# A change to a kernel

A Trainium2 kernel in Tile. Each change is traced through the code before it is run; then its result is given, and at the end why.

## The inputs

From the reference program:

~~~python
D_MODEL = 1024
BATCH = 1
SEQ = 256
DEPTH = 2
CTX_LEN = 256
GRID_W = 64
N_MOD = 9
D_FF = 2816
EPS = 1e-6
A_HEADS = 4
A_HEAD_DIM = 128
A_WIDTH = A_HEADS * A_HEAD_DIM
MLSTM_CHUNK = 128
CONV_W = 3
B_GROUPS = 4
B_GROUP_DIM = 128
B_WIDTH = B_GROUPS * B_GROUP_DIM
SGU_CHUNK = 128
EVEN_IN = 4 * A_WIDTH + 4 * A_HEADS + 2 * B_WIDTH
EVEN_MIX = A_WIDTH + B_WIDTH
C_HEADS = 16
C_KV_HEADS = 4
C_GROUP = C_HEADS // C_KV_HEADS
C_HEAD_DIM = 64
WINDOW = 128
ATTN_BLOCK = 128
ODD_QKV = (C_HEADS + 2 * C_KV_HEADS) * C_HEAD_DIM
ROPE_BASE = 10000.0
N_EVEN = (DEPTH + 1) // 2
N_ODD = DEPTH // 2
kernel_name = 'hybrid_mlstm_sgu_swa_dit_block'
f32 = jnp.float32
_drawn_inputs = setup_inputs
def setup_inputs(seed: int = 0) -> dict:
    key = jax.random.key(seed)
    ks = jax.random.split(key, 20)
    D = D_MODEL
    def nrm(k, shape, scale):
        return jax.random.normal(k, shape, jnp.float32) * scale
    is_forget = jnp.array([0.0, 1.0, 0.0, 1.0], jnp.float32)[:, None]
    forget_lin = jnp.linspace(3.0, 6.0, A_HEADS, dtype=jnp.float32)[None, :]
    return {
        'x': nrm(ks[0], (BATCH, SEQ, D), 1.0),
        'c': nrm(ks[1], (BATCH, D), 1.0),
        'ctx': nrm(ks[2], (BATCH, CTX_LEN, D), 1.0),
        'c_ctx': nrm(ks[3], (D,), 1.0),
        'ada_w': nrm(ks[4], (DEPTH, D, N_MOD * D), 0.5 * D ** -0.5),
        'ada_b': nrm(ks[5], (DEPTH, N_MOD * D), 0.02),
        'ffn_w_in': nrm(ks[6], (DEPTH, 2, D, 2 * D_FF), D ** -0.5),
        'ffn_w_out': nrm(ks[7], (DEPTH, 2, D_FF, D), D_FF ** -0.5),
        'even_w_in': nrm(ks[8], (N_EVEN, D, EVEN_IN), D ** -0.5),
        'even_w_out': nrm(ks[9], (N_EVEN, EVEN_MIX, D), EVEN_MIX ** -0.5),
        'mlstm_conv': nrm(ks[10], (N_EVEN, CONV_W, 2 * A_WIDTH), CONV_W ** -0.5),
        'mlstm_gate_b': is_forget * forget_lin + nrm(ks[11], (N_EVEN, 4, A_HEADS), 0.1),
        'mlstm_norm': 1.0 + nrm(ks[12], (N_EVEN, A_HEADS, A_HEAD_DIM), 0.05),
        'sgu_norm': 1.0 + nrm(ks[13], (N_EVEN, B_WIDTH), 0.05),
        'sgu_ws': nrm(ks[14], (N_EVEN, B_GROUPS, SGU_CHUNK, SGU_CHUNK), SGU_CHUNK ** -0.5),
        'sgu_b': 1.0 + nrm(ks[15], (N_EVEN, B_GROUPS, SGU_CHUNK), 0.1),
        'odd_w_qkv': nrm(ks[16], (N_ODD, D, ODD_QKV), D ** -0.5),
        'odd_w_out': nrm(ks[17], (N_ODD, C_HEADS * C_HEAD_DIM, D), (C_HEADS * C_HEAD_DIM) ** -0.5),
        'attn_sink': nrm(ks[18], (N_ODD, C_HEADS), 0.5),
        'final_norm': 1.0 + nrm(ks[19], (D,), 0.05),
    }
def setup_inputs(seed=0):
    import zlib
    import numpy as np
    out = dict(_drawn_inputs(seed))
    spreads = {}
    factors = {'mlstm_norm': 8.0, 'sgu_norm': 7.518, 'sgu_b': 3.764, 'attn_sink': 40.877}
    for name, (base, spread) in spreads.items():
        noise = np.random.default_rng([zlib.crc32(name.encode()), seed]).standard_normal(out[name].shape)
        drawn = base * np.exp(spread * noise) if base else spread * noise
        out[name] = __import__('jax').numpy.asarray(drawn.astype(out[name].dtype))
    for name, factor in factors.items():
        out[name] = (out[name] * factor).astype(out[name].dtype)
    return out
~~~

## The kernel

This version passes the check below. Parts that the changes do not touch are left out, as marked.

~~~python
from contextlib import ExitStack
import numpy as np
import concourse.bass as bass
import concourse.tile as tile
from concourse import mybir
from concourse._compat import with_exitstack
F32 = mybir.dt.float32
F32R = mybir.dt.float32r
BF16 = mybir.dt.bfloat16
AF = mybir.ActivationFunctionType
ALU = mybir.AluOpType
AX = mybir.AxisListType
# ... lines 13 to 15 left out
EPS = 1e-6
KT = 8
# ... lines 18 to 34 left out
    def start(tag):
        units.extend(("st", tag, j) for j in range(4))
# ... lines 37 to 88 left out
ADA = make_ada()
def make_groups():
    items = []
    for n, (mode, pos, _, _, _, width) in enumerate(ADA):
        for p in range(width // 256):
            at = {"s": -10 + n, "t": pos + 3.5, "b": pos + 3.5}[mode]
            items.append((at, "a", (n, p)))
    for j in range(4):
        items.append((-9 + 2 * j + 0.5, "u", [j]))
    for i in range(4, len(UNITS), 2):
        items.append((i, "u", list(range(i, min(i + 2, len(UNITS))))))
    items.sort(key=lambda t: t[0])
    groups = []
    off = 0
    for _, k, v in items:
        cols = 2048 if k == "a" else sum(unit_cols(UNITS[i]) for i in v)
        groups.append((k, v, cols, off))
# ... lines 106 to 108 left out
NEXT = {t: INDEX["st", n, 0] + 3.5 if n else len(UNITS) for t, n in
        (("f00", "e"), ("f01", "f10"), ("f10", "o"), ("f11", None))}
LAST = [max(v) if k == "u" else ADA[v[0]][1] for k, v, _, _ in GROUPS]
C_ID, C_FOLD, C_N = 0, 128, 256
L_MF, L_MB, L_COS, L_SIN, L_SWP, L_N = 0, 128, 256, 512, 768, 896
S_C, S_AB, S_GB, S_CV, S_SB, S_SK, S_FN, S_N = 0, 16, 160, 161, 185, 189, 205, 213
M_WS, M_SG, M_MN, M_N = 0, 512, 1024, 1536
class Trunk:
    def __init__(self, ctx, tc, a):
        self.tc, self.nc, self.a, self.ctx = tc, tc.nc, a, ctx
        self.V, self.S, self.G, self.M = tc.nc.vector, tc.nc.scalar, tc.nc.gpsimd, tc.nc.tensor
        self.cp = ctx.enter_context(tc.tile_pool(name="cp", bufs=1))
        self.ring = ctx.enter_context(tc.tile_pool(name="ring", bufs=RING))
        self.tp = ctx.enter_context(tc.tile_pool(name="tp", bufs=5))
        self.pp = ctx.enter_context(tc.tile_pool(name="pp", bufs=8, space=PSUM))
        self.dma_ptr = 0
        self.left = [len(v) if k == "u" else 1 for k, v, _, _ in GROUPS]
        self.raw = {}
        self.slot = {}
        self.live = [0, 0]
# ... lines 129 to 131 left out
        for g, (k, v, _, _) in enumerate(GROUPS):
# ... lines 133 to 141 left out
        self.done_ptr = 0
        self.w = {}
        self.ada_ptr = 0
        self.folds = []
        self.posts = []
        self.ticks = 0
# ... lines 148 to 153 stand in the diff
        return self.tp.tile([128, cols], F32, tag="s", name=name, bufs=8)
    def bank(self, name="bank"):
        return self.pp.tile([128, 512], F32, tag="p", name=name)
    def pump(self):
        while self.dma_ptr < len(GROUPS):
            g = self.dma_ptr
# ... lines 160 to 169 left out
            t = pool.tile([128, 2048], F32, tag=tag, name=tag, bufs=n)
            src = self.a["w"][off:off + cols * 128].rearrange("(p c) -> p c", p=128)
            self.nc.sync.dma_start(t[:, :cols], src)
            self.raw[g] = t
            self.dma_ptr += 1
    def used(self, g):
        self.left[g] -= 1
        if not self.left[g]:
            self.raw.pop(g)
            self.live[self.slot.pop(g)] -= 1
        self.pump()
    def widen(self, tag):
        self.extra = self.xs.enter_context(self.tc.tile_pool(name="x" + tag, bufs=1))
        self.limit = NEXT[tag]
        self.pump()
    def narrow(self):
        if self.extra is None:
            return
        while self.live[1]:
# ... lines 189 to 192 left out
    def prep_lo(self):
        if self.half is None:
            return
        i, src, n, g = self.half
        self.half = None
        hi, lo = self.w[i]
        self.V.tensor_tensor(lo[:, :n], src, hi[:, :n].bitcast(F32), ALU.subtract)
        self.used(g)
    def prep(self):
# ... lines 202 to 210 left out
        src = self.raw[g][:, c:c + n]
        hi = self.ring.tile([128, 1024], F32R, tag="wh", name="wh")
        lo = self.ring.tile([128, 1024], F32R, tag="wl", name="wl")
        self.S.copy(hi[:, :n], src)
# ... lines 215 to 217 left out
        self.half = (i, src, n, g)
        return True
    def weight(self, u):
        i = INDEX[u]
        while self.prep_ptr <= i:
# ... lines 223 to 226 left out
    def done(self, u, ahead=True):
        i = INDEX[u]
        assert i == self.done_ptr, (u, i, self.done_ptr)
        self.w.pop(i)
        self.done_ptr += 1
        n = 0
        while ahead and self.prep_ptr < self.done_ptr + RING and n < 2 and self.prep():
            n += 1
    def tick(self):
        self.ticks += 1
        while self.folds and self.folds[0][0] + self.lag <= self.ticks:
# ... lines 238 to 241 left out
            if mode == "t" and pos < self.done_ptr:
                self.ada()
    def fill(self):
        if self.ada_ptr < len(ADA):
            mode, pos = ADA[self.ada_ptr][:2]
            if mode == "b" and pos == self.done_ptr:
# ... lines 248 to 258 stand in the diff
        _, _, l, j, c0, w = ADA[n]
        ps = self.bank("pada")
        for r in range(w // 256):
            g = self.where["a", n, r][0]
            while g not in self.raw:
                assert self.prep_ptr < self.done_ptr + RING and self.prep()
# ... lines 265 to 272 left out
        self.posts.append((l, j, c0, w, ps))
    def post(self):
        while self.posts and len(self.folds) < 2:
            l, j, c0, w, ps = self.posts.pop(0)
            t0 = self.tmp("ada0")
            self.S.copy(t0[:, 0:w], ps[:, 0:w])
            t1 = self.tp.tile([128, 512], F32, tag="ada1", name="ada1", bufs=2)
            self.V.transpose(t1[:, 0:w], t0[:, 0:w])
            self.folds.append((self.ticks, l, j, c0, w, t1))
    def settle(self):
        while self.posts or self.folds:
            self.post()
            self.fold()
    def fold(self, most=9):
        for _ in range(min(most, len(self.folds))):
            _, l, j, c0, w, t1 = self.folds.pop(0)
            ps = self.bank("pfold")
            self.M.matmul(ps[:, 0:w // 16], lhsT=self.C[:, C_FOLD:C_FOLD + 128],
                          rhs=t1[:, 0:w].rearrange("p (c s) -> p c s", s=32)[:, :, 0:2], start=True, stop=True)
            v = ps[:, 0:w // 16].rearrange("p (t q s) -> p q t s", q=4, s=2)
            mod = self.MOD[l, j]
            ks = slice(c0 // 128, (c0 + w) // 128)
            for q in range(4):
                r = slice(32 * q, 32 * q + 32)
                self.V.scalar_tensor_tensor(
                    mod[r, ks, :], v[r, q], 0.5 if j in (2, 8) else 1.0,
                    self.AB[r, l, j, ks].unsqueeze(2).to_broadcast([32, w // 128, 2]),
                    ALU.mult, ALU.add)
    def mm3(self, ps, wh, wl, xh, xl, start, stop):
        self.M.matmul(ps, lhsT=wh, rhs=xh, start=start, stop=False)
        self.M.matmul(ps, lhsT=wh, rhs=xl, start=False, stop=False)
        self.M.matmul(ps, lhsT=wl, rhs=xh, start=False, stop=stop)
    def unit(self, u, ps, lo, hi, kn=KT, src=None):
        wh, wl = self.weight(u)
        xh, xl = src or (self.NH, self.NL)
        for kt in range(kn):
            c = slice(128 * kt, 128 * kt + 128)
# ... lines 310 to 317 stand in the diff
            emit(*range(2 if first else KT))
            if first:
                for _ in range(2):
                    self.ada()
            self.post()
        for n, kt in enumerate(order):
            wh, wl = self.weight(("st", tag, n // 2))
            cs = [slice(512 * (n % 2) + 128 * i, 512 * (n % 2) + 128 * i + 128) for i in range(4)]
            for i, (lo, hi) in enumerate(spans):
                ps = pss[i][:, 0:hi - lo]
                if n:
                    self.mm3(ps, wh[:, cs[i]], wl[:, cs[i]], xh[:, kt, lo:hi], xl[:, kt, lo:hi], False, n == KT - 1)
                else:
                    self.M.matmul(ps, lhsT=wh[:, cs[i]], rhs=xh[:, kt, lo:hi], start=True, stop=False)
                    self.M.matmul(ps, lhsT=wl[:, cs[i]], rhs=xh[:, kt, lo:hi], start=False, stop=False)
                if mid and n:
                    mid(n, i)
            if n == 0:
                for i, (lo, hi) in enumerate(spans):
                    self.M.matmul(pss[i][:, 0:hi - lo], lhsT=wh[:, cs[i]], rhs=xl[:, kt, lo:hi], start=False, stop=False)
                    if mid:
# ... lines 339 to 347 stand in the diff
        self.SM = cp.tile([128, S_N], F32, name="SM")
        self.C = cp.tile([128, C_N], F32, name="C")
        self.H = cp.tile([128, KT, 512], F32, name="H")
        self.NH = cp.tile([128, KT, 512], F32R, name="NH")
        self.NL = cp.tile([128, KT, 512], F32R, name="NL")
        self.SS = cp.tile([128, 512], F32, name="SS")
        self.SC = cp.tile([128, KT, 32], F32, name="SC")
        self.ONE = cp.tile([128, 128], F32, name="ONE")
        self.NHF = cp.tile([128, 4], F32, name="NHF")
# ... lines 357 to 360 left out
        nc.sync.dma_start(self.SM, a["small"])
# ... lines 362 to 367 left out
        V.memset(self.NHF, -0.5)
        V.memset(self.SC, 0.0)
        S.activation(self.SC[:, :, 0:2], self.SM[:, S_C:S_C + 16].rearrange("p (k s) -> p k s", s=2), AF.Silu)
        self.AB = self.SM[:, S_AB:S_AB + 144].rearrange("p (l j t) -> p l j t", l=2, j=9)
        V.tensor_scalar(self.AB[:, :, 1::3, :], self.AB[:, :, 1::3, :], 1.0, None, ALU.add)
# ... lines 373 to 378 left out
    def masks(self):
        t = self.tmp("mk")
        self.G.dma_start(t[:, 0:256], self.a["late"][:, L_MF:L_MF + 256])
        self.G.tensor_copy(self.MKB, t[:, 0:256].rearrange("p (d s) -> p d s", d=2))
    def sumsq(self, m, c0):
        x = self.H[:, m, c0:512]
        t = self.SS if m == 0 else self.tmp("sq")
        self.S.activation(t[:, c0:512], x, AF.Square)
        self.SQ = t
    def sumsq_add(self, m, c0):
        if m > 1:
            self.V.tensor_tensor(self.SS[:, c0:512], self.SS[:, c0:512], self.SQ[:, c0:512], ALU.add)
    def rstd(self, c0):
        V, M = self.V, self.M
        t0 = c0 // 128
        self.settle()
        ms = self.small("ms")
        for src in (self.SS, self.SQ):
            if src is self.SQ:
                self.fill()
            ps = self.bank("pss")
            for t in range(t0, 4):
                M.matmul(ps[:, t:t + 1], lhsT=src[:, 128 * t:128 * t + 128], rhs=self.ONE[:, 0:1], start=True, stop=True)
            if src is self.SS:
                V.tensor_scalar(ms[:, t0:4], ps[:, t0:4], 1.0 / D, EPS, ALU.mult, ALU.add)
            else:
                V.scalar_tensor_tensor(ms[:, t0:4], ps[:, t0:4], 1.0 / D, ms[:, t0:4], ALU.mult, ALU.add)
        r = self.small("r")
        self.G.tensor_tensor(r[:, t0:4], ms[:, t0:4], self.NHF[:, t0:4], ALU.pow)
        self.fill()
        if not self.done_ptr:
            for _ in range(2):
# ... lines 411 to 417 left out
    def norm(self, l, js, jc, c0):
        R = self.rstd(c0)
        sh, sc = self.MOD[l, js], self.MOD[l, jc]
        V, S = self.V, self.S
        w = slice(c0, 512)
        def emit(*ks):
# ... lines 424 to 447 left out
    def ffn(self, l, i, c0, js, jc, jg):
        V, S = self.V, self.S
        gate = self.MOD[l, jg]
        emit = self.norm(l, js, jc, c0)
        self.lag = 1
        mid = None
        if (l, i) == (0, 0):
# ... lines 455 to 459 left out
            self.weight(("st", "f00", 0))
            def mid(kt, x):
                if kt % 2 == 0 and kt < 6 and x == 3:
                    self.fold()
                    self.weight(("st", "f00", kt // 2 + 1))
                    emit(kt + 2, kt + 3)
# ... lines 466 to 471 left out
        with self.tc.tile_pool(name=f"ffn{l}{i}", bufs=1) as fp:
# ... lines 473 to 475 left out
            ready = dict(zip(STARTS[tag][0], self.start(tag, emit, [(c0, 512)] * 4, mid=mid, first=mid is not None)))
            if mid:
                self.masks()
            def proj(u):
                if u in ready:
                    return ready[u]
                ps = self.bank()
# ... lines 483 to 487 left out
            for p, (fa, fb) in enumerate(PARTS):
                for f in range(fa, fb):
                    ug, uu = ("wi", l, i, 0, f), ("wi", l, i, 1, f)
                    pg = proj(ug)
                    sg = self.tmp("sg")
# ... lines 493 to 495 left out
                    hd = self.tmp("hd")
# ... lines 497 to 502 left out
                for m in range(8):
                    u = ("wo", l, i, p, m)
                    ps = self.bank()
                    self.unit(u, ps[:, 0:n], 0, n, kn=fb - fa, src=(HH, HL))
# ... lines 507 to 514 left out
    def even(self):
        nc, V, S, G, M = self.nc, self.V, self.S, self.G, self.M
        emit = self.norm(0, 3, 4, 0)
        self.narrow()
        self.lag = 3
        with self.tc.tile_pool(name="ev", bufs=1) as ep:
            MX = ep.tile([128, M_N], F32, name="MX")
            G.dma_start(MX, self.a["mix"])
# ... lines 523 to 529 stand in the diff
            COL = {k: ep.tile([128, 4, 36], F32, name="col" + k) for k in "AXWI"}
            DEC = ep.tile([128, 2, 4, 4], F32, name="DEC")
            CV = self.SM[:, S_CV:S_CV + 24].rearrange("p (i w) -> p i w", w=3)
# ... lines 533 to 539 stand in the diff
                for t, b in ((IG, 0), (Z, 64)):
                    S.activation(t[0:4], ps[b:b + 4], AF.Identity, bias=gb[b:b + 4])
                    src = ps[b + 32:b + 36].rearrange("p (s t) -> p s t", s=2)[:, :, ::-1]
                    S.activation(t[32:36].rearrange("p (s t) -> p s t", s=2), src, AF.Identity, bias=gb[b + 32:b + 36])
                return IG, Z
            def rows(IG, Z):
                r = slice(0, 36)
                st = {}
                def natural(dst, fn):
                    fn(dst[0:32], slice(0, 32), lambda x: x)
                    fn(dst[32:36].rearrange("p (s t) -> p s t", s=2)[:, :, ::-1], slice(32, 36),
                       lambda x: x.rearrange("p (s t) -> p s t", s=2))
                def chunked(dst, c, fn):
                    n = (c // 2) * 2 + 1 - c % 2
# ... lines 554 to 560 stand in the diff
                    V.scalar_tensor_tensor(Z[r], Z[r], 0.0, e[r], ALU.min, ALU.subtract)
                    b = ep.tile([128, 512], F32, tag="E", name="rb", bufs=2)
                    for c in range(4):
                        q = slice(128 * c, 128 * c + 128)
                        V.tensor_tensor_scan(b[r, q], self.ONE[r, 0:128], Z[r, q], 0.0, ALU.mult, ALU.add)
                    A = ep.tile([128, 512], F32, tag="E", name="rA", bufs=2)
                    V.tensor_tensor(A[r], IG[r], b[r], ALU.subtract)
                    u = ep.tile([128, 512], F32, tag="ktk", name="ru")
                    MP = self.small("MP")
                    DL = self.small("DL")
                    V.memset(MP[r, 0:1], 0.0)
                    for c in range(4):
                        q = slice(128 * c, 128 * c + 128)
                        last = slice(128 * c + 127, 128 * c + 128)
                        V.tensor_tensor_scan(u[r, q], self.ONE[r, 0:128], A[r, q], 0.0 if c == 0 else MP[r, c:c + 1], ALU.mult, ALU.max)
                        V.tensor_tensor(DL[r, c:c + 1], MP[r, c:c + 1], u[r, last], ALU.subtract)
                        if c < 3:
                            V.tensor_tensor(MP[r, c + 1:c + 2], b[r, last], u[r, last], ALU.add)
# ... lines 579 to 585 stand in the diff
                        last = slice(128 * c + 127, 128 * c + 128)
                        chunked(WA, c, lambda o, p, q: V.tensor_scalar(o, A[p, q], u[p, last], None, ALU.subtract))
                        chunked(IR, c, lambda o, p, q: V.tensor_scalar(o, u[p, q], -1.0, MP[p, c:c + 1], ALU.mult, ALU.add))
                    DR = self.small("DR", 32)
                    idv = self.ID[r, 0:64].rearrange("p (d x) -> p d x", d=2)[:, :, 0:4]
                    drv = DR[r].rearrange("p (d h c) -> p d h c", d=2, h=4)
                    for c in range(4):
                        V.tensor_scalar(drv[:, :, :, c], idv, st["DL"][r, c:c + 1], None, ALU.mult)
                    st.update(AN=AN, XM=XM, WA=WA, IR=IR, DR=DR)
                def columns():
                    for pair, fns in ((("AN", "XM"), ("A", "X")), (("WA", "IR"), ("W", "I"))):
                        ps = self.bank("pcol")
                        for n, k in enumerate(pair):
                            for c in range(4):
                                o = 144 * n + 36 * c
                                M.transpose(ps[:, o:o + 36], st[k][r, 128 * c:128 * c + 128], self.ID[r, 0:36])
                        if "W" in fns:
                            M.matmul(ps[:, 288:320], lhsT=self.ONE[r, 0:128], rhs=st["DR"][r, 0:32], start=True, stop=True)
                            S.activation(DEC, ps[:, 288:320].rearrange("p (d h c) -> p d h c", d=2, h=4), AF.Exp)
                        for n, k in enumerate(fns):
                            S.activation(COL[k], ps[:, 144 * n:144 * n + 144].rearrange("p (c x) -> p c x", c=4),
                                         AF.Copy if k == "A" else AF.Exp)
                    nat = self.tmp("nat")
                    u = st["u"]
                    natural(nat, lambda o, p, w: V.tensor_scalar(o, w(u[p]), -1.0, None, ALU.mult))
                    S.copy(NUH, nat[r])
                    V.tensor_tensor(NUL, nat[r], NUH.bitcast(F32), ALU.subtract)
# ... lines 613 to 633 stand in the diff
                        q = slice(128 * c, 128 * c + 128)
                        M.matmul(pS[:, q], lhsT=K[:, q], rhs=Q[:, q], start=True, stop=True)
                    for c in range(4):
                        q = slice(128 * c, 128 * c + 128)
                        M.transpose(pT[:, q], K[:, q], self.ID)
                    KTK = st["K"] = ep.tile([128, 512], F32, tag="ktk", name="ktk")
                    S.copy(KTK, pT)
                def weights():
                    kw = st["kw"] = ep.tile([128, 2, 3, 128], F32, tag="kw", name="kw")
                    for d in range(2):
                        r = 32 * d + h
                        OH = st["OH", d] = ep.tile([36, 128], F32R, tag="oh", name="oh", bufs=2)
                        V.tensor_scalar(OH, self.ONE[0:36], self.ID[0:36, r:r + 1], None, ALU.mult)
                        for p in range(3):
                            c = chunks[d][p]
                            V.tensor_scalar(kw[:, d, p], st["K"][:, 128 * c:128 * c + 128], COL["W"][:, c, r:r + 1], C0, ALU.mult, ALU.mult)
                def decay(d):
                    r = 32 * d + h
                    OH = st["OH", d]
                    pN = self.bank("pN")
                    M.matmul(pN, lhsT=OH, rhs=NUH, start=True, stop=False, skip_group_check=True)
                    M.matmul(pN, lhsT=OH, rhs=NUL, start=False, stop=False, skip_group_check=True)
                    M.matmul(pN, lhsT=self.IDB, rhs=self.MKB[:, d].unsqueeze(1).to_broadcast([128, 4, 128]), start=False, stop=True, skip_group_check=True)
                    pC = self.bank("pC")
                    for p in range(3):
                        M.matmul(pC[:, 129 * p:129 * p + 129], lhsT=st["kw"][:, d, p], rhs=V1[:, chunks[d][p], h], start=True, stop=True)
                    E = st["E", d] = ep.tile([128, 512], F32, tag="E", name="E", bufs=2)
                    for c in range(4):
                        q = slice(128 * c, 128 * c + 128)
                        S.activation(E[:, q], pN[:, q], AF.Exp, bias=COL["A"][:, c, r:r + 1])
                    CS = st["C", d] = ep.tile([128, 3, 129], F32, tag="CS", name="CS", bufs=2)
# ... lines 665 to 677 stand in the diff
                            c = chunk[p]
                            M.matmul(ps[:, 129 * n:129 * n + 129], lhsT=E[:, 128 * c:128 * c + 128], rhs=V1[:, c, h], start=True, stop=True)
                            if p:
                                M.matmul(pb[:, 129 * n:129 * n + 129], lhsT=Q[:, 128 * c:128 * c + 128], rhs=CS[:, p - 1], start=True, stop=True)
                        for n, p in enumerate(part):
# ... lines 683 to 742 stand in the diff
                    M.transpose(ps[:, 128 * i:128 * i + 128], src[:, 128 * i:128 * i + 128], self.ID)
                q = slice(128 * t, 128 * t + 128)
                pv = ps.rearrange("p (k t) -> p k t", k=4)
                S.copy(self.NH[:, k0:k0 + 4, q], pv)
                V.tensor_tensor(self.NL[:, k0:k0 + 4, q], pv, self.NH[:, k0:k0 + 4, q].bitcast(F32), ALU.subtract)
            def proj(u):
                ps = self.bank()
                self.unit(u, ps, 0, 512)
                return ps
            def token_major(c0, evac, order=(0, 1, 2, 3)):
                us = [("et", c0, j) for j in range(4)]
                for t in range(4):
                    ps = self.bank()
                    q = slice(128 * t, 128 * t + 128)
                    for n, j in enumerate(order):
                        wh, wl = self.weight(us[j])
                        for x in range(2):
                            k = 2 * j + x
                            c = slice(512 * x, 512 * x + 512)
# ... lines 762 to 766 left out
                        self.sub()
                    evac(t, ps)
                    if t == 3 and order[0]:
                        for u in us:
                            self.done(u)
                    self.tick()
            def nop():
# ... lines 774 to 783 stand in the diff
            head_len = {}
            self.bg.extend(head(0))
            for i in (5, 2, 6, 3, 7):
# ... lines 787 to 793 stand in the diff
                    self.bg.extend(st)
                self.done(("eqk", i))
                self.tick()
            self.bg.extend([lambda t=t: hnorm(t) for t in range(4)])
            token_major(2576, sgu_gate)
            token_major(2064, sgu_mix)
# ... lines 800 to 805 stand in the diff
                th = self.tmp("ot")
                S.activation(th, ps, AF.Tanh, scale=0.5)
                V.scalar_tensor_tensor(th, th, 1.0, MX[:, M_MN:M_MN + 512], ALU.add, ALU.mult)
                V.scalar_tensor_tensor(HA[:, t], HA[:, t], 0.5, th, ALU.mult, ALU.mult)
            token_major(1536, o_evac, (2, 3, 0, 1))
            gate = self.MOD[0, 5]
            pss = self.start("eo", None, [(0, 512)] * 4, mid=lambda n, i: to_feature(HA[:, 3], 3, 0) if n == i == 3 else None)
            for m in range(8):
                ps = pss[m] if m < 4 else proj(("eo", m))
# ... lines 815 to 821 left out
    def odd(self):
        nc, V, S, G, M = self.nc, self.V, self.S, self.G, self.M
        emit = self.norm(1, 3, 4, 0)
        self.narrow()
        self.lag = 2
        with self.tc.tile_pool(name="od", bufs=1) as op:
            TR = op.tile([128, 640], F32, name="TR")
            G.dma_start(TR, self.a["late"][:, L_COS:L_COS + 640])
            COS, SIN, SWP = TR[:, 0:256], TR[:, 256:512], TR[:, 512:640]
            KF = [op.tile([128, 512], F32, tag="P", name="KF", bufs=5) for _ in range(2)]
# ... lines 832 to 834 left out
            OH = op.tile([128, KT, 256], F32R, name="OH")
            OL = op.tile([128, KT, 256], F32R, name="OL")
            SK = self.SM[:, S_SK:S_SK + 16]
            NSK = op.tile([128, 16], F32, name="NSK")
            V.tensor_scalar(NSK, SK, -1.0, None, ALU.mult)
            Q, ST, PT, P = {}, {}, {}, {}
            def swap(raw):
                ps = self.bank("psw")
                M.matmul(ps[:, 0:256], lhsT=SWP, rhs=raw, start=True, stop=True)
                return ps
            def rope(raw, ps, out):
                t = self.tmp("rp")
                V.tensor_tensor(t[:, 0:256], raw, COS, ALU.mult)
                V.tensor_tensor(t[:, 256:512], ps[:, 0:256], SIN, ALU.mult)
                V.tensor_tensor(out, t[:, 0:256], t[:, 256:512], ALU.add)
            raws = {}
            def q_load(T, ps):
                t = raws[T] = op.tile([128, 256], F32, tag="qr", name="qr", bufs=2)
                S.copy(t, ps[:, 0:256])
            def q_rope(T):
                t = raws.pop(T)
                rope(t, swap(t), t)
                q = Q[T] = op.tile([128, 2, 256], F32R, tag="q", name="q", bufs=3)
# ... lines 858 to 864 left out
            pss = self.start("o", emit, [(0, 512), (0, 512), (256, 512), (256, 512)])
            S.copy(KF[0], pss[0])
            q_load(0, pss[2])
            S.copy(KF[1], pss[1])
# ... lines 869 to 889 left out
            def scores(T, half, t):
                g = 2 * (T // 4) + half
                if half == t == 0:
                    ST[T] = op.tile([128, 5, 4], F32, tag="st", name="st", bufs=3)
                i = 2 * half + t
                st = ST[T]
                b = slice(64 * half, 64 * half + 64)
                ps = self.bank("psc")
                q = slice(128 * t, 128 * t + 128)
                M.matmul(ps, lhsT=Q[T][b, 0, q], rhs=KH[b, g // 2, :], start=True, stop=False, skip_group_check=True)
                M.matmul(ps, lhsT=Q[T][b, 0, q], rhs=KL[b, g // 2, :], start=False, stop=False, skip_group_check=True)
                M.matmul(ps, lhsT=Q[T][b, 1, q], rhs=KH[b, g // 2, :], start=False, stop=False, skip_group_check=True)
# ... lines 902 to 904 left out
                V.tensor_reduce(st[:, 0, i:i + 1], ps, AX.X, ALU.max)
                V.tensor_scalar(st[:, 1, i:i + 1], st[:, 0, i:i + 1], -0.125, NSK[:, hd:hd + 1], ALU.mult, ALU.min)
                p = P[T, half, t] = op.tile([128, 512], F32, tag="P", name="P", bufs=5)
                S.activation(p, ps, AF.Exp, scale=0.125, bias=st[:, 1, i:i + 1], accum_out=st[:, 2, i:i + 1])
            def transposes(T, half, t):
                if t == 0:
                    PT[T, half] = op.tile([128, 4, 256], F32, tag="PT", name="PT", bufs=4)
                p = P.pop((T, half, t))
                ps = self.bank("ppt")
# ... lines 914 to 916 left out
                if half == t == 1:
                    st = ST[T]
                    for x in range(2):
                        hd = head_of(T, x)
                        S.activation(st[:, 3, 2 * x:2 * x + 2], st[:, 1, 2 * x:2 * x + 2], AF.Exp, bias=SK[:, hd:hd + 1])
                    V.tensor_tensor(st[:, 2], st[:, 2], st[:, 3], ALU.add)
                    V.reciprocal(st[:, 4], st[:, 2])
            def values(T):
                ps = self.bank("pov")
# ... lines 926 to 930 left out
                pr = self.bank("prs")
                for t in range(2):
                    for half in range(2):
                        i = 2 * half + t
                        M.matmul(pr[64 * half:64 * half + 64, 128 * t:128 * t + 128], lhsT=ST[T][:, 4, i:i + 1].to_broadcast([128, 64]),
                                 rhs=self.ID, start=True, stop=True)
                rb = self.tmp("rb")
                S.copy(rb[:, 0:256], pr[:, 0:256])
                V.tensor_tensor(rb[:, 256:512], ps[:, 0:256], rb[:, 0:256], ALU.mult)
                S.copy(OH[:, T], rb[:, 256:512])
                V.tensor_tensor(OL[:, T], rb[:, 256:512], OH[:, T].bitcast(F32), ALU.subtract)
                PT.pop((T, 0))
                PT.pop((T, 1))
                Q.pop(T)
# ... lines 945 to 950 stand in the diff
                    qp[T] = self.bank()
                wh, wl = self.weight(("oq", T))
                for kt in (2 * i, 2 * i + 1):
                    c = slice(128 * kt, 128 * kt + 128)
                    self.mm3(qp[T][:, 0:256], wh[:, c], wl[:, c], self.NH[:, kt, 256:512], self.NL[:, kt, 256:512], kt == 0, kt == KT - 1)
                if i == 3:
# ... lines 957 to 962 stand in the diff
                    scores(*items[n])
                if i == 0 and T < 7 and T + 1 >= 2:
                    q_rope(T + 1)
                if T < 6:
                    q_piece(T + 2, i)
                if n >= LAG:
# ... lines 969 to 977 stand in the diff
                else:
                    ps = self.bank()
                    self.unit(("oo", m), ps[:, 0:256], 0, 256, src=(OH, OL))
                    self.done(("oo", m))
                self.sumsq_add(m, 256)
# ... lines 983 to 986 left out
    def final(self):
        R = self.rstd(256)
        self.narrow()
        yv = self.a["y"].rearrange("(k p) t -> p k t", p=128)
        for m in range(KT):
            t = self.tmp("y")
            self.V.scalar_tensor_tensor(t[:, 0:256], R[:, 256:512], self.SM[:, S_FN + m:S_FN + m + 1], self.H[:, m, 256:512], ALU.mult, ALU.mult)
            (self.nc.sync if m % 2 else self.nc.scalar).dma_start(yv[:, m, :], t[:, 0:256])
    def run(self, stop=None):
        self.setup()
        for name, fn in (
# ... lines 998 to 1003 left out
        ):
            fn()
            if stop == name:
                hv = self.a["dbg"].rearrange("(k p) t -> p k t", p=128)
                self.nc.sync.dma_start(hv, self.H)
# ... lines 1009 to 1015 left out
def unit_block(u, w):
# ... lines 1017 to 1019 left out
    if k == "st":
# ... lines 1021 to 1023 left out
    if k == "wi":
        _, l, i, s, f = u
        m = w["ffn_w_in"][l, i][:, s * DFF + 128 * f:s * DFF + 128 * f + 128]
        return colblk(m, 8)
    if k == "wo":
        _, l, i, p, m = u
# ... lines 1030 to 1073 left out
def pack(w):
    flat = np.empty(WFLAT, np.float32)
    for k, v, cols, off in GROUPS:
# ... lines 1077 to 1084 left out
        else:
            _, _, l, j, c0, width = ADA[v[0]]
# ... lines 1087 to 1089 left out
    small = np.zeros((128, S_N), np.float32)
# ... lines 1091 to 1120 left out
~~~

## The check

Each version is built for the chip and then run in the instruction-level simulator with its race detector on. The run must end, and the outputs must be finite and agree with the reference within bounds. A version can fail by a data race, a semaphore race, a deadlock, NaN or inf, wrong values, a read of memory that it has not written, or a refusal by the build. The simulator fills memory that was never written with NaN and refuses most reads of bytes that still belong to an earlier tile. Tile gives a tile its slot at its first write; tiles of one tag take their slots in the order in which the code first writes them, while other ready work may be reordered; a deadlock over slots is found when the kernel is built.

## Change 1, to the kernel above

~~~diff
--- before.py
+++ after.py
@@ -148,6 +148,7 @@
         self.lag = 1
         self.bg = []
         self.subs = 0
+        self.soon = []
     def tmp(self, name, dt=F32, cols=512):
         return self.tp.tile([128, cols], dt, tag="t", name=name)
     def small(self, name, cols=4):
@@ -248,11 +249,21 @@
                 self.ada()
     def sub(self):
         self.subs += 1
+        while self.soon and self.soon[0][0] <= self.subs:
+            self.soon.pop(0)[1]()
         if self.subs % 2 == 0 and self.bg:
             self.bg.pop(0)()
+    def later(self, *fns):
+        for i, fn in enumerate(fns):
+            self.soon.append((self.subs + 1 + i, fn))
+        self.soon.sort(key=lambda t: t[0])
     def drain(self, keep=0):
         while len(self.bg) > keep:
             self.bg.pop(0)()
+            self.flush()
+    def flush(self):
+        while self.soon:
+            self.soon.pop(0)[1]()
     def ada(self):
         n = self.ada_ptr
         self.ada_ptr += 1
@@ -310,8 +321,12 @@
             self.mm3(ps, wh[:, c], wl[:, c], xh[:, kt, lo:hi], xl[:, kt, lo:hi], kt == 0, kt == kn - 1)
             if kt % 2:
                 self.sub()
-    def start(self, tag, emit, spans, src=None, mid=None, first=False):
+    def start(self, *args, **kw):
         pss = [self.bank() for _ in range(4)]
+        for _ in self.steps(pss, *args, **kw):
+            self.sub()
+        return pss
+    def steps(self, pss, tag, emit, spans, src=None, mid=None, first=False):
         order = STARTS[tag][1]
         xh, xl = src or (self.NH, self.NL)
         if emit:
@@ -339,9 +354,9 @@
                         mid(n, i)
             if n % 2:
                 self.done(("st", tag, n // 2), not first or n > 4)
+            yield
         while self.prep_ptr < self.done_ptr + RING - 1 and self.prep():
             pass
-        return pss
     def setup(self):
         nc, a, V, S = self.nc, self.a, self.V, self.S
         cp = self.cp
@@ -523,7 +538,6 @@
             V1 = ep.tile([128, 4, 4, 129], F32, name="V1")
             V.memset(V1[:, :, :, 128:129], 1.0)
             U = ep.tile([128, 4, 512], F32, name="U")
-            UG = ep.tile([128, 512], F32, name="UG")
             HA = ep.tile([128, 4, 512], F32, name="HA")
             NUH = ep.tile([36, 512], F32R, name="NUH")
             NUL = ep.tile([36, 512], F32R, name="NUL")
@@ -533,7 +547,8 @@
             C0 = 0.25 * 128.0 ** -0.5
             qk = {}
             def rows_load(ps):
-                IG, Z = self.tmp("IG"), self.tmp("Z")
+                IG = ep.tile([128, 512], F32, tag="NM", name="IG")
+                Z = ep.tile([128, 512], F32, tag="UG", name="Z")
                 gb = self.SM[:, S_GB:S_GB + 1]
                 G.memset(IG[0:36], 0.0)
                 G.memset(Z[0:36], 0.0)
@@ -554,7 +569,7 @@
                     fn(dst[0:32, 128 * c:128 * c + 128], slice(0, 32), slice(128 * c, 128 * c + 128))
                     fn(dst[32:36, 128 * n:128 * n + 128][:, ::-1], slice(32, 36), slice(128 * c, 128 * c + 128))
                 def scans():
-                    e = self.tmp("re")
+                    e = ep.tile([128, 768], F32, tag="kw", name="re")[:, 0:512]
                     V.scalar_tensor_tensor(e[r], Z[r], -1.0, Z[r], ALU.mult, ALU.min)
                     S.activation(e[r], e[r], AF.Exp)
                     S.activation(e[r], e[r], AF.Ln, bias=self.ONE[r, 0:1])
@@ -579,7 +594,7 @@
                     st.update(b=b, A=A, u=u, MP=MP, DL=DL)
                 def forms():
                     b, A, u, MP = (st[k] for k in ("b", "A", "u", "MP"))
-                    AN, XM, WA, IR = (self.tmp(k) for k in ("AN", "XM", "WA", "IR"))
+                    AN, XM, WA, IR = (U[:, k] for k in range(4))
                     natural(AN, lambda o, p, w: V.tensor_copy(o, w(A[p])))
                     natural(XM, lambda o, p, w: V.scalar_tensor_tensor(o, w(u[p]), -1.0, w(b[p]), ALU.mult, ALU.subtract))
                     for c in range(4):
@@ -613,21 +628,25 @@
                 return [scans, forms, columns]
             def conv(i, ps):
                 y = self.tmp("cy")
+                ths = []
                 yv = y.rearrange("p (s t) -> p s t", s=2)
                 pv = ps.rearrange("p (s t) -> p s t", s=2)
                 S.activation(y, ps, AF.Identity, scale=CV[:, i, 1:2])
-                V.scalar_tensor_tensor(yv[:, :, 1:256], pv[:, :, 0:255], CV[:, i, 0:1], yv[:, :, 1:256], ALU.mult, ALU.add)
-                V.scalar_tensor_tensor(yv[:, :, 0:255], pv[:, :, 1:256], CV[:, i, 2:3], yv[:, :, 0:255], ALU.mult, ALU.add)
-                th = self.tmp("ct")
-                S.activation(th, y, AF.Tanh, scale=0.5)
-                t = ep.tile([128, 512], F32, tag="q" if i < 4 else "k", name="qk", bufs=3)
-                V.scalar_tensor_tensor(t, th, 1.0, y, ALU.add, ALU.mult)
-                qk[i] = t
+                def taps():
+                    V.scalar_tensor_tensor(yv[:, :, 1:256], pv[:, :, 0:255], CV[:, i, 0:1], yv[:, :, 1:256], ALU.mult, ALU.add)
+                    V.scalar_tensor_tensor(yv[:, :, 0:255], pv[:, :, 1:256], CV[:, i, 2:3], yv[:, :, 0:255], ALU.mult, ALU.add)
+                    ths.append(self.tmp("ct"))
+                    S.activation(ths[0], y, AF.Tanh, scale=0.5)
+                def silu():
+                    t = ep.tile([128, 512], F32, tag="q" if i < 4 else "k", name="qk", bufs=3)
+                    V.scalar_tensor_tensor(t, ths[0], 1.0, y, ALU.add, ALU.mult)
+                    qk[i] = t
+                return taps, silu
             def head(h):
-                Q, K = qk.pop(h), qk.pop(4 + h)
                 st = {}
                 chunks = ((0, 1, 2, 3), (1, 0, 3, 2))
                 def scores():
+                    Q, K = st["qk"] = qk.pop(h), qk.pop(4 + h)
                     pS = st["S"] = self.bank("pS")
                     pT = self.bank("pT")
                     for c in range(4):
@@ -665,13 +684,15 @@
                     V.tensor_copy(CS[:, 0], pC[:, 0:129])
                     for p in (1, 2):
                         V.scalar_tensor_tensor(CS[:, p], CS[:, p - 1], DEC[:, d, h, p:p + 1], pC[:, 129 * p:129 * p + 129], ALU.mult, ALU.add)
-                    V.scalar_tensor_tensor(E, st["S"], C0, E, ALU.mult, ALU.mult)
+                    self.later(lambda: V.scalar_tensor_tensor(E, st["S"], C0, E, ALU.mult, ALU.mult))
                 def output(d):
                     r = 32 * d + h
                     chunk = chunks[d]
                     E, CS = st["E", d], st["C", d]
                     NM = ep.tile([128, 4, 129], F32, tag="NM", name="NM")
-                    for ps_, part in ((0, (0, 1)), (1, (2, 3))):
+                    Q = st["qk"][0]
+                    adds = []
+                    for part in ((0, 1), (2, 3)):
                         ps = self.bank("pO")
                         pb = self.bank("pB")
                         for n, p in enumerate(part):
@@ -683,60 +704,73 @@
                             c = chunk[p]
                             if p:
                                 S.activation(NM[:, c], pb[:, 129 * n:129 * n + 129], AF.Copy, scale=COL["I"][:, c, r:r + 1])
-                                V.tensor_tensor(NM[:, c], NM[:, c], ps[:, 129 * n:129 * n + 129], ALU.add)
+                                adds.append((c, ps[:, 129 * n:129 * n + 129]))
                             else:
                                 S.copy(NM[:, c], ps[:, 0:129])
-                    dn = self.small("dn")
-                    den = NM[:, :, 128]
-                    V.scalar_tensor_tensor(dn, den, -1.0, den, ALU.mult, ALU.max)
-                    V.tensor_tensor(dn, dn, COL["X"][:, :, r], ALU.max)
-                    V.reciprocal(dn, dn)
-                    db = dn.unsqueeze(2).to_broadcast([128, 4, 128])
-                    ha = HA[:, :, 128 * h:128 * h + 128]
-                    if d == 0:
-                        V.tensor_tensor(ha, NM[:, :, 0:128], db, ALU.mult)
-                    else:
-                        V.tensor_tensor(NM[:, :, 0:128], NM[:, :, 0:128], db, ALU.mult)
-                        V.tensor_tensor(ha, ha, NM[:, :, 0:128], ALU.add)
+                    def finish():
+                        for c, x in adds:
+                            V.tensor_tensor(NM[:, c], NM[:, c], x, ALU.add)
+                        dn = self.small("dn")
+                        den = NM[:, :, 128]
+                        V.scalar_tensor_tensor(dn, den, -1.0, den, ALU.mult, ALU.max)
+                        V.tensor_tensor(dn, dn, COL["X"][:, :, r], ALU.max)
+                        V.reciprocal(dn, dn)
+                        db = dn.unsqueeze(2).to_broadcast([128, 4, 128])
+                        ha = HA[:, :, 128 * h:128 * h + 128]
+                        if d == 0:
+                            V.tensor_tensor(ha, NM[:, :, 0:128], db, ALU.mult)
+                        else:
+                            V.tensor_tensor(NM[:, :, 0:128], NM[:, :, 0:128], db, ALU.mult)
+                            V.tensor_tensor(ha, ha, NM[:, :, 0:128], ALU.add)
+                    self.later(finish)
                 return [scores, weights, lambda: decay(0), lambda: decay(1), lambda: output(0), lambda: output(1)]
             def hnorm(t):
                 sq = self.tmp("hsq")
+                ms, r = self.small("hms"), self.small("hr")
                 S.activation(sq, HA[:, t], AF.Square)
-                ms = self.small("hms")
-                V.tensor_reduce(ms, sq.rearrange("p (h d) -> p h d", h=4), AX.X, ALU.add)
-                V.tensor_scalar(ms, ms, 1.0 / 128, EPS, ALU.mult, ALU.add)
-                r = self.small("hr")
-                G.tensor_tensor(r, ms, self.NHF, ALU.pow)
-                hv = HA[:, t].rearrange("p (h d) -> p h d", h=4)
-                V.tensor_tensor(hv, hv, r.unsqueeze(2).to_broadcast([128, 4, 128]), ALU.mult)
+                def stats():
+                    V.tensor_reduce(ms, sq.rearrange("p (h d) -> p h d", h=4), AX.X, ALU.add)
+                    V.tensor_scalar(ms, ms, 1.0 / 128, EPS, ALU.mult, ALU.add)
+                    G.tensor_tensor(r, ms, self.NHF, ALU.pow)
+                def scale():
+                    hv = HA[:, t].rearrange("p (h d) -> p h d", h=4)
+                    V.tensor_tensor(hv, hv, r.unsqueeze(2).to_broadcast([128, 4, 128]), ALU.mult)
+                self.later(stats, scale)
             def gelu(ps, out):
-                s = self.tmp("gs")
+                s, xh = self.tmp("gs"), self.tmp("gx")
                 S.activation(s, ps, AF.Square)
-                V.tensor_scalar(s, s, 0.044715, 1.0, ALU.mult, ALU.add)
-                xh = self.tmp("gx")
                 S.activation(xh, ps, AF.Copy, scale=0.5)
-                V.tensor_tensor(s, s, xh, ALU.mult)
-                S.activation(s, s, AF.Tanh, scale=2.0 * 0.7978845608028654)
-                V.scalar_tensor_tensor(out, s, 1.0, xh, ALU.add, ALU.mult)
+                def inner():
+                    V.tensor_scalar(s, s, 0.044715, 1.0, ALU.mult, ALU.add)
+                    V.tensor_tensor(s, s, xh, ALU.mult)
+                    S.activation(s, s, AF.Tanh, scale=2.0 * 0.7978845608028654)
+                return inner, lambda: V.scalar_tensor_tensor(out, s, 1.0, xh, ALU.add, ALU.mult)
             def sgu_gate(t, ps):
                 g = U[:, t]
-                gelu(ps, g)
-                sq = self.tmp("vsq")
-                ms = self.small("vms")
-                S.activation(sq, g, AF.Square, accum_out=ms[:, 0:1])
-                V.tensor_scalar(ms[:, 0:1], ms[:, 0:1], 1.0 / 512, EPS, ALU.mult, ALU.add)
-                r = self.small("vr")
-                G.tensor_tensor(r[:, 0:1], ms[:, 0:1], self.NHF[:, 0:1], ALU.pow)
-                V.scalar_tensor_tensor(g, g, r[:, 0:1], MX[:, M_SG:M_SG + 512], ALU.mult, ALU.mult)
+                inner, outer = gelu(ps, g)
+                ms, r = self.small("vms"), self.small("vr")
+                def square():
+                    outer()
+                    S.activation(self.tmp("vsq"), g, AF.Square, accum_out=ms[:, 0:1])
+                def stats():
+                    V.tensor_scalar(ms[:, 0:1], ms[:, 0:1], 1.0 / 512, EPS, ALU.mult, ALU.add)
+                    G.tensor_tensor(r[:, 0:1], ms[:, 0:1], self.NHF[:, 0:1], ALU.pow)
+                def scale():
+                    V.scalar_tensor_tensor(g, g, r[:, 0:1], MX[:, M_SG:M_SG + 512], ALU.mult, ALU.mult)
+                self.later(inner, square, stats, scale)
             def sgu_mix(t, ps):
                 pm = self.bank("psgu")
                 for i in range(4):
                     q = slice(128 * i, 128 * i + 128)
                     M.matmul(pm[:, q], lhsT=MX[:, M_WS + 128 * i:M_WS + 128 * i + 128], rhs=U[:, t, q], start=True, stop=True)
-                gelu(ps, UG)
-                for i in range(4):
-                    q = slice(128 * i, 128 * i + 128)
-                    V.scalar_tensor_tensor(U[:, t, q], pm[:, q], self.SM[:, S_SB + i:S_SB + i + 1], UG[:, q], ALU.add, ALU.mult)
+                UG = ep.tile([128, 512], F32, tag="UG", name="UG")
+                inner, outer = gelu(ps, UG)
+                def join():
+                    outer()
+                    for i in range(4):
+                        q = slice(128 * i, 128 * i + 128)
+                        V.scalar_tensor_tensor(U[:, t, q], pm[:, q], self.SM[:, S_SB + i:S_SB + i + 1], UG[:, q], ALU.add, ALU.mult)
+                self.later(inner, join)
             def to_feature(src, t, k0):
                 ps = self.bank("ptf")
                 for i in range(4):
@@ -774,10 +808,11 @@
                 pass
             pss = self.start("e", emit, [(0, 512)] * 4)
             gates = rows_load(pss[0])
-            for i, ps in ((0, pss[1]), (4, pss[2]), (1, pss[3])):
-                conv(i, ps)
+            stages = [conv(i, pss[n]) for n, i in ((1, 0), (2, 4), (3, 1))]
+            (t0, s0), (t4, s4), (t1, s1) = stages
+            self.later(t0, t4, s0, t1, s4, s1)
             scans, forms, columns = rows(*gates)
-            self.bg.extend([scans, nop, nop, forms, nop, nop, columns])
+            self.bg.extend([scans, nop, nop, forms, nop, nop, nop, columns])
             def v_evac(t, ps):
                 S.copy(V1[:, t, :, 0:128], ps.rearrange("p (h d) -> p h d", h=4))
             token_major(1024, v_evac)
@@ -787,7 +822,7 @@
                 ps = proj(("eqk", i))
                 if i == 3:
                     self.drain(head_len[1])
-                conv(i, ps)
+                self.later(*conv(i, ps))
                 if i >= 4:
                     st = head(i - 4)
                     head_len[i - 4] = len(st)
@@ -800,6 +835,7 @@
             def o_evac(t, ps):
                 if t == 0:
                     self.drain()
+                    self.flush()
                 if t:
                     to_feature(HA[:, t - 1], t - 1, 0)
                 to_feature(U[:, t], t, 4)
@@ -945,6 +981,7 @@
                 ST.pop(T)
             items = [(T, half, t) for T in range(8) for half in range(2) for t in range(2)]
             LAG = 3
+            EARLY = (27, 28, 29, 30, 32, 34)
             qp = {}
             def q_piece(T, i):
                 if i == 0:
@@ -957,6 +994,8 @@
                     q_load(T, qp.pop(T))
                     self.done(("oq", T))
                     self.tick()
+            pss = [self.bank() for _ in range(4)]
+            early = self.steps(pss, "oo", None, [(0, 256)] * 4, src=(OH, OL))
             for n in range(len(items) + LAG):
                 T, i = n // 4, n % 4
                 if n < len(items):
@@ -969,9 +1008,12 @@
                     transposes(*items[n - LAG])
                 if i == 3 and T > 0:
                     values(T - 1)
+                if n in EARLY:
+                    next(early)
             values(7)
+            for _ in early:
+                pass
             gate = self.MOD[1, 5]
-            pss = self.start("oo", None, [(0, 256)] * 4, src=(OH, OL))
             for m in range(8):
                 if m < 4:
                     ps = pss[m]
~~~

### Trace

1. The hunks, in order.
 - `self.soon = []`: a new Python list.
 - `sub`, `later`, `drain`, `flush`: deferred closures fire by the count `self.subs`. No memory is touched.
 - `start` becomes a wrapper over the generator `steps`. It takes four banks of tag "p" and calls `self.sub()` after each of 8 steps.
 - `UG` leaves the fixed tiles. `IG` moves to tag "NM", `Z` to tag "UG", and `re` to tag "kw" (768 columns).
 - `AN, XM, WA, IR` become `U[:, k]`.
 - `conv` is split into `taps` and `silu`. `head` pops `qk` inside `scores`. The E multiply and the tail of `output` are deferred.
 - `hnorm`, `gelu`, `sgu_gate` and `sgu_mix` are split.
 - The `bg` list gains one `nop`. `o_evac` flushes.
 - In `odd`, the "oo" start runs inside the score loop at n in `(27, 28, 29, 30, 32, 34)`.

2. Count of subs. `unit` with 8 k-tiles gives 4, `token_major` gives 4 per t (16 in all, taking the sub to sit in the `for n, j` loop as its indentation shows), and `start` gives 8. The "wo" units come eight at a time, so their total is even for any `fb - fa`. Call the count at the end of start "e" s, which is even. The background list pops at s+2, s+4 and so on.

3. First deferrals: `self.later(t0, t4, s0, t1, s4, s1)` fires at s+1 to s+6. Tag "t" has 5 slots. y0, y4, y1 are written at once, ct0 at s+1 and ct4 at s+2, which makes 5. Does ct1 find a slot? s0 at s+3 ends y0 and ct0, so ct1 at s+4 makes 4. Were an `ada0` written by the tick after s+4, it would make 5, and its transpose would free it. Even with all five slots full, s0 needs no "t" tile, so no cycle forms. The PSUM banks pss[1], pss[2] and pss[3] last until t0, t4 and t1, beside one token bank and one `pada` bank. This closes.

4. `rows`. `scans` pops at s+2, `forms` at s+8, and `columns` is entry 8 at s+16, the last sub of `token_major(1024)`. IG (tag "NM") and Z (tag "UG") are written on 0:36 by `G.memset`, then read in `scans`. The next "NM" tile comes in head 0's `output` and the next "UG" tile in `sgu_mix`, both much later in code. `e` is 512 columns of a 768-column tile, the same size as `kw` (2*3*128). The "kw" successor is `weights`, after `scans`. Sizes are at most those of the tags' other tiles (516, 512, 768), so the pool does not grow.

5. `U[:, k]` as scratch. Writers: `natural` and `chunked` fill partitions 0:32 and 32:36 over all 512 columns. Readers: `M.transpose(..., st[k][r, ...])` with r = 0:36, all written. A `U[:, k]` view is [128, 512], so `dst[32:36].rearrange("p (s t) -> ...")` has the right rank. The next writer is `outer()` of `sgu_gate`, after `columns` in code, and it writes full rows before any full-row read. The start partitions of the Vector operands are as before. No unwritten bytes are read.

6. Does `scores` find its `qk` entries? Head 0 needs 0 and 4, set by s+5. The loop order is 5, 2, 6, 3, 7, with two pops per unit:
 - i=5 pops scores0, weights0; head 1 is appended, list 10.
 - i=2 pops decay0(0), decay0(1); list 8.
 - i=6 pops output0(0), output0(1); head 2 is appended, list 12.
 - i=3 pops scores1, weights1; list 10; `drain(head_len[1])` pops four, down to 6.
 - i=7 pops scores2, weights2; head 3 is appended, list 10, then 14 with the hnorms.
 qk[1] and qk[5] exist at scores1. qk[2] and qk[6] exist at scores2. `conv(7)` fires on the first two subs of `token_major(2576)`, while scores3 is the fifth pop there.

7. `drain` pops before it flushes. Could it run `output` with an E multiply pending? At i=3 the last pops were scores1 and weights1, which defer nothing, and conv6's two closures fired on the first two subs of that unit. `soon` is empty. Each popped entry is then followed by `self.flush()`, so decay1(0)'s multiply precedes output1(0), and output1(0)'s `finish` precedes output1(1). In the steady case decay fires at an even sub, its multiply at the next odd sub, and `output` at least two subs later; `sub` runs `soon` before `bg`. Closed.

8. `NM` has one slot. `finish` of output(0) fires one sub later, output(1) two later, so the old NM's last read precedes the new NM's first write in code. The closures capture `r`, `h`, `d`, `NM` and `adds` per call. `adds` holds pO slices of two banks. Live banks at `output`: unit bank, pO, pB, pO, pB, perhaps pS and a `pada` bank: at most 7 of 8. After output0(1), a conv bank waiting for taps plus the next unit's bank, with two pO and the `pada` bank of the tick after i=6, is 5. Neither `taps` nor `finish` needs a bank.

9. Rings "q" and "k", 3 slots. q3 is written on the second sub of i=7. q0's last read is in output0(1), long past. k7 needs k4, whose last read is in scores0. Tag "E": rb and rA end in `forms`, and head 1's E tiles follow head 0's outputs.

10. SGU and head norm. `sgu_gate(t)` fires inner, square, stats, scale on the next four subs. For t=3 these are the first four of `token_major(2064)`, before `sgu_mix(0)` reads U. `sgu_mix` writes `gs` and `gx` and holds `pm` until +2. `UG` is written and read inside `join`, one slot. Pops in 2576: decay2 x2, output2 x2, scores3, weights3, decay3 x2. In 2064: output3 x2, hnorm x4. output3(1) pops at sub 4, its finish runs at 5, and hnorm(0) reads HA at 6. hnorm(3) pops at the last sub and its scale runs two subs into `token_major(1536)`. `o_evac(0)` comes after four subs and flushes besides. `small` has 8 slots; MP, DL and DR end by `columns`.

11. `odd`. `pss` is taken before the loop but first written at n=27, so it holds no slots earlier. `values(T-1)` runs at i=3: values(5) at n=27, before `next(early)` on that trip, and values(6) at n=31. The six nexts run steps 0 to 3 at 27 to 30, step 4 at 32 and step 5 at 34. Then `values(7)` and steps 6, 7. In natural k order, step k reads OH[:, k] already written, each time. `STARTS["oo"][1]` is left out. An order that puts k-tile 6 in the first four steps or 7 in the first six would read unwritten OH; no printed line shows such an order.

12. Weights. The last `q_piece` is T=5, n=23, so `("oq", 7)` is done before n=27 and `assert i == self.done_ptr` holds for `("st", "oo", 0)` if that unit follows, as it did before. Eight steps call `done` four times. The generator finishes in `for _ in early`, so its trailing prep loop runs.

13. Banks in `odd` from n=27: four pss, leaving four. Score, transpose, and pov with prs need at most two together, each read out by code that needs no further bank. No tick runs between 24 and 34, so no new pada bank appears. The accumulation groups own whole banks, and the interleaved matmuls use others; per the Trainium skill's PSUM page, `first_mm` clears only the bank it writes, so an open group is safe.

14. Start "eo": `mid` needs a fifth bank, as before, and its added subs find `soon` and `bg` empty. In "f00" both lists are empty too.

15. Weighing. No step found a missing write, a wrong order, a slot cycle or an illegal operand. The riskiest new access is the early read of OH in `steps`, closed by `values(T - 1)` standing before `next(early)` and by EARLY trailing it, apart from the hidden order. The version is forecast to pass.

Verdict before the run: it passes the check (chance of passing: 86 in 100).

### Result

The version passed the check.

## Why change 1 passed

A near version deadlocked:

~~~text
DeadlockException: Deadlock detected!
Tile raw_3196 (needed by I-3197, InstDMACopy from kernel.py::173) is waiting for a slot of tag 'raw' (without tag= or offset=, a tile's tag is its name) of pool 'ring' (bufs=4); all of that tag's slots are held by raw_2761, raw_2794, raw_2937, raw_2995.
Tile re_3032 (needed by I-3033, InstTensorScalarPtr from kernel.py::573) is waiting for a slot of tag 't' of pool 'tp' (bufs=5); all of that tag's slots are held by ct_3020, ct_3030, cy_3005, cy_3007, cy_3009.
If the tiles on a line above must be live at the same time, raise bufs= for their tag or give some of them another tag.
  line 1159, in kernel: with tile.TileContext(nc) as tc:
~~~

From that version to this one:

~~~diff
--- before.py
+++ after.py
@@ -570,5 +570,5 @@
                     fn(dst[32:36, 128 * n:128 * n + 128][:, ::-1], slice(32, 36), slice(128 * c, 128 * c + 128))
                 def scans():
-                    e = self.tmp("re")
+                    e = ep.tile([128, 768], F32, tag="kw", name="re")[:, 0:512]
                     V.scalar_tensor_tensor(e[r], Z[r], -1.0, Z[r], ALU.mult, ALU.min)
                     S.activation(e[r], e[r], AF.Exp)
~~~

The place nearest to breaking is the scratch tile of `scans`. After start "e", `conv` has written three `cy` tiles of tag "t". `self.later(t0, t4, s0, t1, s4, s1)` gives one `ct` at the first sub and a second at the second. Inside `sub`, the `soon` loop runs before the `bg` pop, so on the second sub `t4` comes first and `scans` right after it. All five slots of "t" are then in use, and `s0`, the first silu that ends a `cy` and a `ct`, stands one sub later in the code.

In the near version `e = self.tmp("re")` was a sixth tile of that tag. Its message names that state: `re_3032` waits for "t", held by `ct_3020`, `ct_3030`, `cy_3005`, `cy_3007`, `cy_3009`. Likely the silus that would free a slot were queued behind the blocked write; the message does not say so. The `raw` wait is the other blocked tile it lists.

This version takes `e` from tag "kw" of pool `ep`. No earlier tile holds that slot, and `weights` asks for it only after `scans` has last read `e`. The rule, from the task text and the message: a tile gets its slot at first write, in code order within a tag.

On a chip. No chip run of this version is shown, and a pass in the simulator leaves that open.

The trace in hindsight. The forecast was right, but no step closed the decisive risk. Step 3 counted five "t" tiles at the second sub. Step 4 put `scans` on that same sub, yet checked `re` only for size and order, never asking why it had left "t". Step 3's "so no cycle forms" is sound only because no sixth tile precedes `s0`; the near run shows the five-full state deadlocking once one does.

Step 10 is false in "hnorm(3) pops at the last sub": the pops in `token_major(2064)` are at 2 and 4 for the outputs and 6, 8, 10, 12 for `hnorm`, so it pops at sub 12 and scales at 14.

Step 11 rested on the left-out `STARTS` order, and step 12 on the left-out order of the units; the pass settles both doubts.

To carry over. When closures are deferred by a counter, list the live tiles of each tag at every count, including background work popped on the same count, and check that no tile beyond `bufs` is first written before the code that frees a slot.
